# A change to a kernel

A Trainium2 kernel in Tile. Each change is traced through the code before it is run; then its result is given, and at the end why.

## The inputs

From the reference program:

~~~python
D_MODEL = 1024
BATCH = 1
SEQ = 512
DEPTH = 1
D_MIX = D_MODEL
SB_HEADS = 8
SB_HEAD_DIM = 64
SB_WIDTH = SB_HEADS * SB_HEAD_DIM
RW_HEADS = 8
RW_HEAD_DIM = 64
RW_WIDTH = RW_HEADS * RW_HEAD_DIM
LORA_W = 64
LORA_A = 64
LORA_G = 128
RW_IN = 3 * RW_WIDTH + LORA_W + LORA_A + LORA_G
SB_IN = 3 * SB_WIDTH
N_IN = SB_IN + RW_IN
Q_BLOCK = 128
N_GROUPS = 4
EXPERTS_PER_GROUP = 8
N_EXPERTS = N_GROUPS * EXPERTS_PER_GROUP
TOP_K_IN_GROUP = 2
D_EXPERT = 256
RMS_EPS = 1e-6
GN_EPS = 64e-5
HEAD_DIM = 64
A_Q_HEADS = 8
A_KV_HEADS = 2
A_WINDOW = 128
B_GROUPS = ((128, 1), (512, 4), (2048, 16))
B_HEADS_PER_GROUP = 8
A_WIDTH = A_Q_HEADS * HEAD_DIM
B_WIDTH = B_HEADS_PER_GROUP * HEAD_DIM
N_BRANCHES = 2
N_BUCKETS = 32
MAX_DISTANCE = 1024
REL_HEADS = A_Q_HEADS + len(B_GROUPS) * B_HEADS_PER_GROUP
IN_WIDTH = sum(PROJ_SIZES)
EPS = 1e-6
NEG_INF = -1e30
_drawn_inputs = setup_inputs
def setup_inputs(seed=0):
    out = dict(first_inputs(seed))
    for name, value in second_inputs(seed + 1).items():
        if name != "x":
            out[name + "_2"] = value
    return out
def setup_inputs(seed=0):
    import zlib
    import numpy as np
    out = dict(_drawn_inputs(seed))
    spreads = {}
    factors = {'sb_out_g': 3.172,
     'rw_w2': 4.104,
     'rw_a0': 3.041,
     'rw_k_k': 3.72,
     'rw_k_a': 4.116,
     'rw_ln_w': 3.579,
     'rw_ln_b': 4.055,
     'router_grp_b': 6.473,
     'router_exp_b': 5.078,
     'final_norm_g': 2.838,
     'norm_gain_2': 8.0,
     'q_norm_a_2': 8.0,
     'k_norm_a_2': 8.0,
     'q_norm_b_2': 8.0,
     'k_norm_b_2': 8.0,
     'sink_a_2': 8.0,
     'b_merge_2': 8.0}
    for name, (base, spread) in spreads.items():
        noise = np.random.default_rng([zlib.crc32(name.encode()), seed]).standard_normal(out[name].shape)
        drawn = base * np.exp(spread * noise) if base else spread * noise
        out[name] = jnp.asarray(drawn.astype(out[name].dtype))
    for name, factor in factors.items():
        out[name] = (out[name] * factor).astype(out[name].dtype)
    return out
~~~

## The kernel

This version passes the check below. Parts that the changes do not touch are left out, as marked.

~~~python
import math
from contextlib import ExitStack
import numpy as np
import concourse.bass as bass
import concourse.tile as tile
from concourse import mybir
from concourse.masks import make_identity
F = mybir.dt.float32
R = mybir.dt.float32r
BF = mybir.dt.bfloat16
I32 = mybir.dt.int32
AF = mybir.ActivationFunctionType
OP = mybir.AluOpType
AX = mybir.AxisListType
PSUM = bass.MemoryType.PSUM
DRAM = bass.MemoryType.DRAM
S, D = 512, 1024
NT = S // 128
KD = D // 128
N_IN = 3328
# ... lines 21 to 27 stand in the diff
_cols = 0
for _n, _w in (("xmask", 128), ("hind", 8), ("hT", 256), ("e0", 520), ("eye2", 64), ("ustr", 128), ("io512", 512), ("e64", 32), ("tok", 4), ("trash", 8),
                ("i8", 8)):
# ... lines 31 to 33 left out
BIAS = [(128, 128, 384, 1, 1, 0), (64, 64, 256, 1, 1, 512), (64, 0, 128, 4, 1, 896), (64, 0, 128, 4, 4, 1152)]
NVEC = 1408
def buckets():
    oh = np.zeros((33, NVEC), np.float32)
    for hw, off, width, stride, dil, c0 in BIAS:
# ... lines 39 to 49 left out
ROWS = {}
# ... lines 51 to 54 left out
    ROWS[_n] = (_r, _k)
    _r += _k
NROWS = _r
def make_consts():
    c = np.zeros((128, CST_W), np.float32)
    def put(n, a):
        c0, w = CST[n]
# ... lines 62 to 70 left out
    hind = np.zeros((128, 2, 4), np.float32)
# ... lines 72 to 91 left out
def lay(z):
# ... lines 93 to 97 left out
    for n, (_, k) in ROWS.items():
        v = np.asarray(z[n]).reshape(k, -1)
        rows.append(v if v.shape[1] == 128 else np.concatenate([v, v], 1))
    o["prow"] = c(np.concatenate(rows, 0))
    o["w2a2"] = c(np.concatenate([z["rw_w2"][0], z["rw_a2"][0]], 0))
    wi = np.asarray(z["w_in"][0])
# ... lines 104 to 110 stand in the diff
    o["wo_sb"] = c(wo[:512].reshape(4, 128, 4, 256).transpose(2, 1, 0, 3))
    o["wo_rw"] = c(wo[512:].reshape(2, 2, 128, 2, 512).transpose(0, 3, 2, 1, 4))
    w2 = np.asarray(z["w_in_2"][0])
# ... lines 114 to 123 left out
    return bass.AP(tensor=ap.tensor, offset=ap.offset + (n - 1) * ap.ap[-1][0],
                   ap=[*ap.ap[:-1], [-ap.ap[-1][0], n]])
def weave(*gens):
    live = list(gens)
    while live:
        for g in list(live):
            for _ in range(g[1]):
                try:
                    c = next(g[0])
                except StopIteration:
# ... lines 134 to 146 stand in the diff
        self.ctx, self.tc, self.nc, self.a = ctx, tc, tc.nc, a
        self.dbg = dbg or {}
    def pool(self, name, **kw):
        return self.ctx.enter_context(self.tc.tile_pool(name=name, bufs=1, reuse_waits="tile", **kw))
    def dump(self, name, ap, dst=None):
        if name in self.dbg:
            self.nc.sync.dma_start(dst(self.dbg[name]) if dst else self.dbg[name], ap)
    def t(self, pool, name, shape, dt=F, tag=None, bufs=1):
        return pool.tile(shape, dt, name=name, tag=tag or name, bufs=bufs)
    def split(self, src, hi, lo, scale=None):
        nc = self.nc
        if scale is None:
            nc.scalar.activation(hi, src, AF.Copy)
            nc.vector.tensor_tensor(lo, src, hi.bitcast(F), op=OP.subtract)
        else:
            nc.scalar.activation(hi, src, AF.Copy, scale=scale)
            nc.vector.scalar_tensor_tensor(lo, src, scale, hi.bitcast(F), op0=OP.mult, op1=OP.subtract)
# ... lines 164 to 168 left out
    def setup(self):
# ... lines 170 to 175 left out
        self.par = self.t(G, "par", [128, NROWS])
        self.omu = self.t(G, "omu", [128, 14])
        self.h = self.t(G, "hres", [128, NT, D])
        self.PS = self.pool("psum", space=PSUM)
        self.DR = self.pool("dram", space=DRAM)
    def consts(self, pool, first, last):
# ... lines 182 to 188 stand in the diff
    def pc(self, n, j):
        r0, k = ROWS[n]
        return self.par[:, r0 + j:r0 + j + 1]
    def pa(self, name="pa"):
        return self.PS.tile([128, 512], F, name=name, tag="pa", bufs=2)
    def pb(self, name="pb"):
        return self.PS.tile([128, 512], F, name=name, tag="pb", bufs=2)
    def p1(self, name, tag):
        return self.PS.tile([128, 512], F, name=name, tag=tag, bufs=1)
    def bias_vectors(self, el):
        nc, a = self.nc, self.a
        rb = self.t(self.P1, "relb", [33, 32])
# ... lines 201 to 203 left out
        for c0 in range(0, NVEC, 512):
            n = min(512, NVEC - c0)
            oh = el("oh")
# ... lines 207 to 212 left out
    def rsqrt(self, out, ss, scale, eps):
        nc = self.nc
        nc.vector.tensor_scalar(out, ss, scale, eps, op0=OP.mult, op1=OP.add)
        n = 1
        for s in out.shape[1:]:
            n *= s
        e = self.nhalf[:out.shape[0], :n]
        nc.gpsimd.tensor_tensor(out, out, e if len(out.shape) == 2 else e.rearrange("p (a b) -> p a b", b=out.shape[2]),
                                op=OP.pow)
    def phase1(self):
        nc, a = self.nc, self.a
        tt, ts, stt = nc.vector.tensor_tensor, nc.vector.tensor_scalar, nc.vector.scalar_tensor_tensor
        eye = self.ident
        P1 = self.P1 = self.tc.alloc_tile_pool(name="p1", bufs=1, reuse_waits="tile")
# ... lines 227 to 235 stand in the diff
        def dense(jobs):
            nxt = jobs[0][0]()
            for j, (_, run) in enumerate(jobs):
                cur = nxt
                nxt = jobs[j + 1][0]() if j + 1 < len(jobs) else None
                yield from run(*cur)
        def fm(j, sink):
            def run(wh, wl):
                ps = self.pa("u")
# ... lines 245 to 315 stand in the diff
            rk = rbs[hf]
            rn = nb[hf][0:4, :]
# ... lines 318 to 324 stand in the diff
                lerp(ps, 13, xg)
                nc.scalar.activation(xg, xg, AF.Sigmoid)
            def key(j):
                def f(ps):
                    p = 2 * hf + j
                    lerp(ps, 4 + p, kt[j])
                    if j == 1:
                        ssk = self.pb("ssk")
                        for q in range(2):
                            sq = el("sq")
# ... lines 335 to 352 left out
            def elem(p, j):
# ... lines 354 to 360 left out
                al = el("al")
# ... lines 362 to 372 left out
                nc.vector.tensor_copy(pcd[:, p, :], Pd[:, :, 64])
                tt(rqv[p][:, :, 0:64], Pd[:, :, 1:65], ch(r), op=OP.mult)
                kk = el("kk")
# ... lines 376 to 391 stand in the diff
            o = 2 + 6 * hf
            jobs += [fm(o, key(0)), fm(o + 1, key(1)), fm(o + 2, rec(0)), fm(o + 3, val(0)), fm(o + 4, rec(1)), fm(o + 5, val(1))]
            return jobs
        zo = [None] * 4
        def rwkv(hf):
            rw_ = lambda name, shape, dt=F, **kw: self.t(PB, name, shape, dt, **kw)
# ... lines 398 to 400 left out
            tiles = {}
            def chunks():
                for p in pr2:
                    for h in range(2):
                        for c4 in range(2):
                            ps = self.pb("xt")
                            for c in range(4):
                                cc = c4 * 4 + c
                                nc.tensor.matmul(ps[:, c * 128:(c + 1) * 128], bk[p][64 * h:64 * h + 64, cc, :],
                                                 rqv[p][64 * h:64 * h + 64, cc, 0:128], start=True, stop=True)
# ... lines 411 to 444 stand in the diff
                tiles[p] = [bk[p], W]
                for c4 in range(2):
                    ps = self.pb("bkT")
                    for c in range(4):
                        nc.tensor.transpose(ps[:, c * 128:(c + 1) * 128], bk[p][:, c4 * 4 + c, :], eye)
                    nc.scalar.activation(bk[p][:, c4 * 4:c4 * 4 + 4, :], ps.rearrange("p (c t) -> p c t", t=128), AF.Copy)
                    yield CR[2]
                    pq = self.pb("qvT")
                    for c in range(4):
# ... lines 454 to 460 stand in the diff
                    for c in range(4):
                        for h in range(2):
                            cc = c4 * 4 + c
                            nc.tensor.matmul(ps[0:64, (c * 2 + h) * 64:(c * 2 + h + 1) * 64], XT[64:128, p % 2, cc, h, 64:128],
                                             W[64:128, cc, h, 64:128], start=True, stop=True)
                    nc.scalar.activation(W[0:64, c4 * 4:c4 * 4 + 4, :, 64:128],
                                         ps[0:64, :].rearrange("p (c h t) -> p c h t", c=4, h=2), AF.Copy)
                    yield CR[2]
# ... lines 469 to 480 stand in the diff
                for g in range(16):
                    nc.tensor.matmul(pz[32:64, g * 32:(g + 1) * 32], XT[0:32, pp, g // 2, g % 2, 96:128], T0[:, g, :],
# ... lines 483 to 506 left out
                for c in range(NCH):
                    for h in range(2):
                        hs = slice(64 * h, 64 * h + 64)
# ... lines 510 to 512 left out
                p1 = self.pb("prt")
                for c in range(NCH):
                    for h in range(2):
                        hs = slice(64 * h, 64 * h + 64)
                        nc.tensor.matmul(p1[hs, c * 64:(c + 1) * 64], W[0:64, c, h, 0:64], XT[0:64, pp, c, h, 0:64], start=True, stop=True)
                tt(Rt, p1.rearrange("p (c t) -> p c t", t=64), rqv[p][:, :, 0:64], op=OP.add)
                tiles[p] += [Rt, Mt]
                yield CR[3]
            def chain(p):
# ... lines 522 to 529 stand in the diff
                            hs = slice(64 * h, 64 * h + 64)
                            nc.tensor.matmul(pst[hs, c * 64:(c + 1) * 64], BK[:, c, hs], W[:, c, h, 64:128], start=True, stop=(c == 0))
                            if c:
                                nc.tensor.matmul(pst[hs, c * 64:(c + 1) * 64], Mt[hs, c, :], St[hs, c, :], start=False, stop=True)
                        ts(St[:, c + 1, :], pst[:, c * 64:(c + 1) * 64], pcd[:, p, c:c + 1], None, op0=OP.mult)
                    for h in range(2):
                        hs = slice(64 * h, 64 * h + 64)
                        nc.tensor.matmul(po[hs, c * 64:(c + 1) * 64], XT[:, pp, c, h, 0:64], W[:, c, h, 64:128], start=True, stop=(c == 0))
                        if c:
                            nc.tensor.matmul(po[hs, c * 64:(c + 1) * 64], Rt[hs, c, :], St[hs, c, :], start=False, stop=True)
                    yield CR[4]
                O = dd_("O", [128, NCH, 64])
                nc.scalar.activation(O, po.rearrange("p (c t) -> p c t", t=64), AF.Copy)
# ... lines 543 to 549 stand in the diff
                s2 = one("gs2", [128, NCH], bufs=2)
                nc.vector.tensor_reduce(s2, sq, axis=AX.X, op=OP.add)
                self.rsqrt(s2, s2, 1.0 / 64, 64e-5)
                yield CR[4]
                pbn = self.pb("pbn")
                nc.tensor.matmul(pbn, self.c("hT")[32:36, pp * 128:(pp + 1) * 128], nb[hf][32:36, :], start=True, stop=True)
# ... lines 556 to 562 stand in the diff
                        hs = slice(64 * h, 64 * h + 64)
# ... lines 564 to 570 stand in the diff
                tt(y, y, pg, op=OP.mult)
                zo[p] = y
                self.dump(f"orw{p}", y)
                yield CR[4]
            yield from chunks()
            p0, p1 = pr2
            yield from weave((inverse(), 1), (front_a(p0), 1))
            yield from weave((front_b(p0), 1), (front_a(p1), 1))
            yield from weave((front_b(p1), 1), (chain(p0), 1))
            yield from chain(p1)
# ... lines 581 to 587 stand in the diff
                if kh == 0:
                    st[c] = [self.pa("v") for _ in range(2)]
                for i in range(NT):
                    ps = st[c][i // 2][:, (i % 2) * 256:(i % 2) * 256 + 256]
                    for k in range(4):
                        t0 = slice(i * 128, (i + 1) * 128)
                        self.mm3(ps, xh[:, 4 * kh + k, t0], xl[:, 4 * kh + k, t0], wh[:, k, :], wl[:, k, :],
                                 kh == 0 and k == 0 and i % 2 == 0, kh == 1 and k == 3 and i % 2 == 1)
# ... lines 596 to 614 stand in the diff
                nc.scalar.activation(sp[:, 0:N], pz[:, 0:N], AF.Sigmoid, scale=0.125)
                for z, fill in ((sm, 1.0), (sp, 0.0)):
                    d = z[:, N - 128:N]
# ... lines 618 to 620 left out
                nc.gpsimd.memset(I[:, N:N + 1], 1.0)
                nc.vector.tensor_tensor_scan(rev(I[:, 0:N]), rev(sm[:, 0:N]), rev(sm[:, 0:N]), 1.0, op0=OP.mult, op1=OP.bypass)
                tt(sp[:, 0:N], sp[:, 0:N], I[:, 1:N + 1], op=OP.mult)
                st[i, h] = sp
# ... lines 625 to 656 stand in the diff
                    s0(*inst[j])
                if 0 <= j - 1 < n:
# ... lines 659 to 665 stand in the diff
                for i in range(NT):
                    ps = self.pa("wo")
                    for k in range(2):
                        t0 = slice(i * 128, (i + 1) * 128)
# ... lines 670 to 676 stand in the diff
                for i2 in range(2):
                    ps = self.pa("wo")
                    for i1 in range(2):
                        for k in range(4):
                            t0 = slice((2 * i2 + i1) * 128, (2 * i2 + i1 + 1) * 128)
                            self.mm3(ps[:, i1 * 256:(i1 + 1) * 256], oh[:, k, t0], ol[:, k, t0], wh[:, k, :], wl[:, k, :],
# ... lines 683 to 689 stand in the diff
                pass
# ... lines 691 to 727 stand in the diff
        PB.release()
        P1.release()
    def phase2(self):
        nc, a = self.nc, self.a
        P2 = self.tc.alloc_tile_pool(name="p2", bufs=1, reuse_waits="tile")
        P = P2
        t = lambda name, shape, dt=F, **kw: self.t(P, name, shape, dt, **kw)
        tt, ts, red = nc.vector.tensor_tensor, nc.vector.tensor_scalar, nc.vector.tensor_reduce
        wg, wu, wd = (a[n][0] for n in ("exp_w_gate", "exp_w_up", "exp_w_down"))
        EW = {}
        def load_e(e):
            for n, src, c in (("g", wg, 8), ("u", wu, 8), ("d", wd, 2)):
# ... lines 740 to 746 stand in the diff
        for e in range(4):
            load_e(e)
        P = self.tc.alloc_tile_pool(name="p2r", bufs=1, reuse_waits="tile")
        xr = self.DR.tile([512, 1024], F, name="xr")
# ... lines 751 to 759 left out
        rb = t("rb", [128, 36])
        for n, c0, w in (("router_grp_b", 0, 4), ("router_exp_b", 4, 32)):
            src = a[n]
            nc.gpsimd.dma_start(rb[:, c0:c0 + w], bass.AP(tensor=src.tensor, offset=src.offset, ap=[[0, 128], [1, w]]))
        ustr = t("ustrb", [128, 128], BF)
        nc.vector.tensor_copy(ustr, self.c("ustr"))
        ones = t("onesb", [128, 128], BF)
        nc.gpsimd.memset(ones, 1.0)
        xn = []
        ss, rs = t("ss2", [128, NT]), t("rs2", [128, NT])
# ... lines 770 to 777 left out
        xT = t("xnT", [128, 8, 512])
# ... lines 779 to 801 left out
        red(gm, lg, axis=AX.X, op=OP.max)
        eg = t("eg", [128, NT, 4])
        tt(eg, lg, b3(gm, 4), op=OP.subtract)
        nc.scalar.activation(eg, eg, AF.Exp)
        gv = t("gv", [128, NT])
        red(gv, eg, axis=AX.X, op=OP.add)
# ... lines 808 to 813 left out
        red(m1, se, axis=AX.X, op=OP.max)
# ... lines 815 to 817 left out
        red(m2, sf, axis=AX.X, op=OP.max)
        o2 = first(sf, m2, 8, "o2")
        tt(e2, m2, m1, op=OP.subtract)
# ... lines 821 to 841 left out
        red(rj, tmp, axis=AX.X, op=OP.add)
        tt(tmp, Mv, self.c("e64")[:, None, None, :].to_broadcast([128, 2, NT, 32]), op=OP.mult)
        red(bj, tmp, axis=AX.X, op=OP.add)
        ts(ok, rj, 64.0, None, op0=OP.is_lt)
        tt(bj, bj, rj, op=OP.add)
        trash = self.c("trash").rearrange("p (j i) -> p j i", j=2)
        tt(bj, bj, trash, op=OP.subtract)
        tt(bj, bj, ok, op=OP.mult)
        si = t("si", [128, 2, NT], I32)
        tt(si, bj, trash, op=OP.add)
# ... lines 852 to 861 left out
        tt(ok, self.rest, w, op=OP.mult)
# ... lines 863 to 957 left out
        tt = nc.vector.tensor_tensor
        n = nc.values_load(self.nrest[0:1, 0:1], min_val=0, max_val=1024)
        with tc.If(n > 0):
            P = tc.alloc_tile_pool(name="po", bufs=1)
# ... lines 962 to 1003 left out
    def phase3(self):
        nc, a = self.nc, self.a
        tt, ts, red = nc.vector.tensor_tensor, nc.vector.tensor_scalar, nc.vector.tensor_reduce
        P = self.tc.alloc_tile_pool(name="p3", bufs=1, reuse_waits="tile")
        t = lambda name, shape, dt=F, **kw: self.t(P, name, shape, dt, **kw)
        eye = self.ident
# ... lines 1010 to 1013 left out
        src = a["sink_a_2"]
        nc.gpsimd.dma_start(nsink, bass.AP(tensor=src.tensor, offset=src.offset, ap=[[0, 128], [1, 8]]))
        ts(nsink, nsink, -1.0, None, op0=OP.mult)
        ah = t("ah", [128, KD, S], R)
        al = t("al", [128, KD, S], R)
        Q = self.tc.alloc_tile_pool(name="p3n", bufs=1, reuse_waits="tile")
        fg = self.t(Q, "fg", [128, D])
        src = a["final_norm_g"]
        nc.sync.dma_start(fg, bass.AP(tensor=src.tensor, offset=src.offset, ap=[[0, 128], [1, D]]))
        ss, rs = self.t(Q, "ss3", [128, 2, NT]), self.t(Q, "rs3", [128, 2, NT])
        x2d = self.DR.tile([512, 1024], F, name="x2d")
        xs = []
# ... lines 1026 to 1045 left out
        Q = self.tc.alloc_tile_pool(name="p3a", bufs=1, reuse_waits="tile")
# ... lines 1047 to 1049 left out
        def load(src, kd=KD):
# ... lines 1051 to 1053 left out
        tiles = {
            1: lambda z, i: z[:, i * 128:(i + 1) * 128],
            4: lambda z, i: z.rearrange("p (l r) -> p r l", r=4)[:, i, :],
        }
# ... lines 1058 to 1072 left out
        def fm(w, xh, xl, kd, sink):
            for j in range(2):
                wh, wl = wx("wh3", [128, kd, 128]), wx("wl3", [128, kd, 128])
                self.split(w[:, :, j * 128:(j + 1) * 128], wh, wl)
                ps = self.pa("fm")
                for k in range(kd):
                    self.mm3(ps, wh[:, k, :], wl[:, k, :], xh[:, k, :], xl[:, k, :], k == 0, k == kd - 1)
                sink(j, ps)
                yield
# ... lines 1082 to 1352 left out
        def run(*gens):
            for _ in weave(*gens):
                pass
# ... lines 1356 to 1358 left out
        vs, v0, vv, proj = v_b(0)
# ... lines 1360 to 1363 left out
        vs, v0, vv, proj = v_b(1)
# ... lines 1365 to 1370 left out
        Q = self.tc.alloc_tile_pool(name="p3b", bufs=1, reuse_waits="tile")
# ... lines 1372 to 1444 left out
~~~

## The check

Each version is built for the chip and then run in the instruction-level simulator with its race detector on. The run must end, and the outputs must be finite and agree with the reference within bounds. A version can fail by a data race, a semaphore race, a deadlock, NaN or inf, wrong values, a read of memory that it has not written, or a refusal by the build. The simulator fills memory that was never written with NaN and refuses most reads of bytes that still belong to an earlier tile. Tile gives a tile its slot at its first write; tiles of one tag take their slots in the order in which the code first writes them, while other ready work may be reordered; a deadlock over slots is found when the kernel is built.

## Change 1, to the kernel above

~~~diff
--- before.py
+++ after.py
@@ -21,7 +21,7 @@
 RW0 = 1536
 NCH = 8
 CDEC = math.exp(-0.5)
-EL = 8
+EL = 7
 CR = (0.6, 2.7, 0.5, 0.9, 0.9)
 NEG = -1e30
 CST = {}
@@ -104,7 +104,7 @@
     order = [24, 25]
     for hf in range(2):
         order += [16 + 2 * hf, 17 + 2 * hf, 12 + 2 * hf, 20 + 2 * hf, 13 + 2 * hf, 21 + 2 * hf]
-    order += list(range(8))
+    order += [0, 4, 1, 5, 2, 6, 3, 7]
     o["wi"] = c(wi.reshape(8, 128, 26, 128).transpose(2, 1, 0, 3)[order])
     o["wv"] = c(wi[:, 1024:1536].reshape(2, 4, 128, 2, 256).transpose(3, 0, 2, 1, 4))
     wo = np.asarray(z["w_out"][0])
@@ -134,13 +134,15 @@
                     live.remove(g)
                     break
                 yield c
-def mix(main, fill, unit):
+def mix(main, fill):
     credit = 0.0
     for c in main:
-        credit += c or 0.0
-        while credit >= unit:
-            credit -= unit
-            next(fill, None)
+        credit += c
+        while credit > 0:
+            u = next(fill, None)
+            if u is None:
+                break
+            credit -= u
         yield
 class K:
     def __init__(self, ctx, tc, a, dbg=None):
@@ -182,7 +184,7 @@
         c0, c1 = CST[first][0], CST[last][0] + CST[last][1]
         self.c0 = c0
         self.cst = self.t(pool, "cst" + first, [128, c1 - c0])
-        self.nc.scalar.dma_start(self.cst, self.a["consts"][:, c0:c1])
+        return lambda: self.nc.scalar.dma_start(self.cst, self.a["consts"][:, c0:c1])
     def c(self, n):
         c0, w = CST[n]
         return self.cst[:, c0 - self.c0:c0 - self.c0 + w]
@@ -227,9 +229,13 @@
         one = lambda name, shape, dt=F, **kw: self.t(P1, name, shape, dt, **kw)
         xh = one("xh", [128, KD, S], R, tag="b16", bufs=2)
         xl = one("xl", [128, KD, S], R, tag="b16", bufs=2)
-        def wsplit(src, shape):
+        def wload(src, shape):
             w = one("w", list(shape), tag="wr", bufs=2)
             nc.sync.dma_start(w, src)
+            return w
+        def wsplit(src, shape, w=None):
+            if w is None:
+                w = wload(src, shape)
             wh, wl = (one(n, list(shape), R, tag="wx", bufs=4) for n in ("wh", "wl"))
             self.split(w, wh, wl)
             return wh, wl
@@ -245,71 +251,73 @@
                 for k in range(KD):
                     self.mm3(ps, wh[:, k, :], wl[:, k, :], xh[:, k, :], xl[:, k, :], k == 0, k == KD - 1)
                     if k == 3:
-                        yield
+                        yield 2.6
                 sink(ps)
-                yield
+                yield 2.6
             return lambda: wsplit(a["wi"][j], (128, KD, 128)), run
-        self.consts(P1, "xmask", "eye2")
-        rbs = [one(f"rqvbk{hf}", [128, 2, NCH, 320], tag="rb", bufs=2) for hf in range(2)]
+        cst = self.consts(P1, "xmask", "eye2")
         ss, rs = one("ss1", [128, NT]), one("rs1", [128, NT])
-        rsb = one("rsb", [128, 512])
         g2 = one("g2", [128, 512])
         xg = one("xgt", [128, 512])
+        vs = one("vs", [128, NT, 512])
         pcd = one("pcd", [128, 4, NCH])
         nb = [one("nb", [36, 512], bufs=2) for _ in range(2)]
         PB = self.tc.alloc_tile_pool(name="p1b", bufs=1, reuse_waits="tile")
         PE = self.tc.alloc_tile_pool(name="p1e", bufs=1, reuse_waits="tile")
         e_ = lambda name, shape, dt=F, **kw: self.t(PE, name, shape, dt, **kw)
         el = lambda name, shape=(128, 512), dt=F: e_(name, list(shape), dt, tag="el", bufs=EL)
-        xs = one("xs", [128, D], tag="wx", bufs=4)
         rows = el("rows", [NROWS, 128])
         nc.scalar.dma_start(rows, a["prow"])
-        x0 = []
+        for i in range(NT):
+            nc.sync.dma_start(self.h[:, i, :], a["x"][0, i * 128:(i + 1) * 128, :])
+        w0 = wload(a["wi"][0], (128, KD, 128))
+        xT = one("xT", [128, KD, 512], tag="rb", bufs=2)
         for k in range(KD // 2):
-            z = el(f"xT{k}", [128, 512])
-            nc.sync.dma_start(z, a["xT"][128 * k:128 * k + 128])
-            x0.append(z)
+            nc.sync.dma_start(xT[:, 2 * k:2 * k + 2, :], a["xT"][256 * k:256 * k + 256].rearrange("(a p) s -> p a s", p=128))
         ps = self.pb("prow")
         nc.tensor.transpose(ps[:, :NROWS], rows, eye[:NROWS, :NROWS])
         nc.vector.tensor_copy(self.par, ps[:, :NROWS])
         r0, n = ROWS["shift_mu"]
         ts(self.omu, self.par[:, r0:r0 + n], -1.0, 1.0, op0=OP.mult, op1=OP.add)
-        first = fm(0, None)[0]()
-        for k in range(KD):
-            if k >= KD // 2:
-                z = el(f"xT{k}", [128, 512])
-                nc.sync.dma_start(z, a["xT"][128 * k:128 * k + 128])
-                x0.append(z)
-            self.split(x0[k], xh[:, k, :], xl[:, k, :], self.pc("norm_mix_g", k))
-        for i in range(NT):
-            nc.scalar.dma_start(self.h[:, i, :], a["x"][0, i * 128:(i + 1) * 128, :])
+        r0, n = ROWS["rw_k_a"]
+        omka = one("omka", [128, n])
+        ts(omka, self.par[:, r0:r0 + n], -1.0, 1.0, op0=OP.mult, op1=OP.add)
+        xs = one("xs", [128, D], tag="wx", bufs=4)
+        ones = e_("ones", [128, 128])
+        nc.gpsimd.memset(ones, 1.0)
+        dg = el("dg", [128, NT, 128])
+        rsp = self.pb("rsp")
         for i in range(NT):
             nc.scalar.activation(xs, self.h[:, i, :], AF.Square, accum_out=ss[:, i:i + 1])
-        self.rsqrt(rs, ss, 1.0 / D, 1e-6)
-        ones = e_("ones", [128, 128])
-        nc.gpsimd.memset(ones, 1.0)
-        def spread():
-            dg = el("dg", [128, NT, 128])
-            for i in range(NT):
-                ts(dg[:, i, :], eye, rs[:, i:i + 1], None, op0=OP.mult)
-            ps = self.pb("rsp")
-            nc.tensor.matmul(ps, ones, dg.rearrange("p a b -> p (a b)"), start=True, stop=True)
-            nc.vector.tensor_copy(rsb, ps)
+            self.rsqrt(rs[:, i:i + 1], ss[:, i:i + 1], 1.0 / D, 1e-6)
+            ts(dg[:, i, :], eye, rs[:, i:i + 1], None, op0=OP.mult)
+            nc.tensor.matmul(rsp[:, i * 128:(i + 1) * 128], ones, dg[:, i, :], start=True, stop=True)
+        rsb = el("rsb")
+        nc.vector.tensor_copy(rsb, rsp)
+        first = wsplit(None, (128, KD, 128), w0)
+        cst()
+        for k in range(KD):
+            (nc.vector if k % 3 == 2 else nc.gpsimd).tensor_tensor(xT[:, k, :], xT[:, k, :], rsb, op=OP.mult)
+            self.split(xT[:, k, :], xh[:, k, :], xl[:, k, :], self.pc("norm_mix_g", k))
+        rbs = [one(f"rqvbk{hf}", [128, 2, NCH, 320], tag="rb", bufs=2) for hf in range(2)]
         w2a2 = e_("w2a2", [128, 512])
         nc.scalar.dma_start(w2a2, a["w2a2"])
         nc.scalar.dma_start(g2, a["rw_g2"][0])
         ch = lambda z: z.rearrange("p (c t) -> p c t", t=64)
         L = e_("lora", [128, 512])
         hind = self.c("hind").rearrange("p (a b) -> p a b", b=4)
+        hrk = one("hrk", [128, 4, 4])
+        for p in range(4):
+            ts(hrk[:, p, :], hind[:, p % 2, :], self.pc("rw_r_k", p), None, op0=OP.mult)
         rqv, bk = [None] * 4, [None] * 4
         XT = self.h.rearrange("p i f -> p (i f)").rearrange("p (a c h t) -> p a c h t", a=2, c=NCH, h=2)
         msk = self.c("xmask")
         def lerp(ps, j, out, view=lambda z: z):
             u = el("u", [128, 520])
             nc.gpsimd.memset(u[:, 0:1], 0.0)
-            tt(u[:, 1:513], ps, rsb, op=OP.mult)
+            nc.scalar.activation(u[:, 1:513], ps, AF.Copy)
             y = el("y")
-            nc.scalar.activation(y, u[:, 1:513], AF.Copy, scale=self.omu[:, j:j + 1])
+            nc.scalar.activation(y, ps, AF.Copy, scale=self.omu[:, j:j + 1])
             stt(out, view(u[:, 0:512]), self.pc("shift_mu", j), view(y), op0=OP.mult, op1=OP.add)
         def rw_dense(hf):
             kt = [e_(f"kt{j}", [128, 512], tag="kt", bufs=2) for j in range(2)]
@@ -318,7 +326,6 @@
             jobs = []
             r_ = {}
             def lora_w(ps):
-                spread()
                 lerp(ps, 12, L)
                 nc.scalar.activation(L[0:64, :], L[0:64, :], AF.Tanh)
             def lora_g(ps):
@@ -376,16 +383,17 @@
                 stt(kk, k, self.pc("rw_k_k", p), rnb, op0=OP.mult, op1=OP.mult)
                 tt(rqv[p][:, :, 64:128], Pd[:, :, 0:64], ch(kk), op=OP.mult)
                 Pi = decay(1.0)
-                tt(kk, al, kk, op=OP.mult)
+                gt = nc.gpsimd.tensor_tensor
+                gt(kk, al, kk, op=OP.mult)
                 tt(bk[p][:, :, 0:64], Pi[:, :, 1:65], ch(kk), op=OP.mult)
-                ts(al, al, -1.0, self.pc("rw_k_a", p), op0=OP.add, op1=OP.mult)
-                stt(al, al, 1.0, k, op0=OP.add, op1=OP.mult)
-                tt(bk[p][:, :, 64:128], Pi[:, :, 1:65], ch(al), op=OP.mult)
-                stt(k, r, self.pc("rw_r_k", p), al, op0=OP.mult, op1=OP.mult)
+                nc.scalar.activation(al, al, AF.Identity, scale=self.pc("rw_k_a", p), bias=omka[:, p:p + 1])
+                gt(al, al, k, op=OP.mult)
+                gt(bk[p][:, :, 64:128], Pi[:, :, 1:65], ch(al), op=OP.mult)
+                gt(k, r, al, op=OP.mult)
                 if j == 1:
                     bsp = self.pb("bsp")
                     for q in range(2):
-                        nc.tensor.matmul(bsp[32:36, :], hind[:, q, :], kt[q], start=(q == 0), stop=(q == 1))
+                        nc.tensor.matmul(bsp[32:36, :], hrk[:, 2 * hf + q, :], kt[q], start=(q == 0), stop=(q == 1))
                     nc.vector.tensor_copy(nb[hf][32:36, :], bsp[32:36, :])
             if hf == 0:
                 jobs += [(lambda: first, fm(0, lora_w)[1]), fm(1, lora_g)]
@@ -411,34 +419,38 @@
                             tt(XT[:, p % 2, c4 * 4:c4 * 4 + 4, h, :], ps.rearrange("p (c t) -> p c t", t=128),
                                msk[:, None, :].to_broadcast([128, 4, 128]), op=OP.mult)
                             yield CR[0]
-            ad = self.DR.tile([2, 32, 32, 32], F, name=f"ad{hf}")
-            td = self.DR.tile([2, 32, 32, 32], F, name=f"td{hf}")
             def inverse():
+                X8 = rw_("T", [128, 2048])
+                AL = X8[:, 0:1024].rearrange("p (t s) -> p t s", s=32)
+                TT = X8[:, 1024:1536].rearrange("p (i t) -> p i t", t=32)
+                pr = X8[:, 1536:2048].rearrange("p (i t) -> p i t", t=32)
+                full = X8[64:128, 0:1024].rearrange("p (i t) -> p i t", t=32)
+                T2 = X8[0:64, :].rearrange("p (g t) -> p g t", t=64)
+                blk = XT.rearrange("p a c h t -> p (a c h) t")
                 for b in range(2):
-                    nc.sync.dma_start(ad[b].rearrange("g s t -> s g t"),
-                                      XT[32 * b:32 * b + 32, :, :, :, 64 + 32 * b:96 + 32 * b].rearrange("s a c h t -> s (a c h) t"))
-                AL = rw_("AL", [128, 32, 32], tag="T", bufs=2)
-                TP = rw_("TP", [128, 2, 16, 32], tag="T", bufs=2)
-                TT, pr = TP[:, 0], TP[:, 1]
+                    bs = slice(32 * b, 32 * b + 32)
+                    nc.vector.transpose(AL[bs], blk[bs, :, 64 + 32 * b:96 + 32 * b].rearrange("s g t -> s t g"))
                 nc.gpsimd.memset(TT, 0.0)
-                TTf, ALf = TT.rearrange("p i t -> p (i t)"), AL.rearrange("p i t -> p (i t)")
                 for e in range(2):
-                    es = slice(64 * e, 64 * e + 64)
-                    nc.scalar.dma_start(AL[es], ad.rearrange("b g s t -> (b g) s t"))
-                    z = TTf[es]
+                    z = X8[64 * e:64 * e + 64, 1024:1536]
                     nc.gpsimd.memset(bass.AP(tensor=z.tensor, offset=z.offset + e, ap=[z.ap[0], [34, 16]]), 1.0)
-                nc.gpsimd.memset(bass.AP(tensor=ALf.tensor, offset=ALf.offset, ap=[ALf.ap[0], [33, 32]]), 1.0)
+                nc.scalar.activation(X8[64:128, 0:1024], X8[0:64, 0:1024], AF.Copy)
                 yield CR[1]
-                for t in range(1, 32):
-                    n2 = (t + 1) // 2
-                    prod = pr[:, 0:n2, 0:t + 1]
-                    tt(prod, TT[:, 0:n2, 0:t + 1], AL[:, None, 0:t + 1, t].to_broadcast([128, n2, t + 1]), op=OP.mult)
-                    nc.vector.tensor_reduce(TT[:, 0:n2, t], prod, axis=AX.X, op=OP.add)
-                    if t % 4 == 0:
+                for u in range(31):
+                    n = u // 2 + 1
+                    z = pr[:, 0:n, u + 1:32]
+                    tt(z, TT[:, 0:n, u:u + 1].to_broadcast([128, n, 31 - u]), AL[:, None, u + 1:32, u].to_broadcast([128, n, 31 - u]), op=OP.mult)
+                    tt(TT[:, 0:n, u + 1:32], TT[:, 0:n, u + 1:32], z, op=OP.add)
+                    if u % 4 == 3:
                         yield CR[1]
-                tv = td.rearrange("b g (s e) t -> e (b g) s t", e=2)
-                for e in range(2):
-                    (nc.sync if e else nc.scalar).dma_start(tv[e], TT[64 * e:64 * e + 64])
+                fv = full.rearrange("p (i e) t -> p i e t", e=2)
+                nc.scalar.activation(fv[:, :, 0, :], TT[0:64], AF.Copy)
+                nc.vector.tensor_copy(fv[:, :, 1, :], TT[64:128])
+                for b in range(2):
+                    nc.vector.transpose(T2[32 * b:32 * b + 32, :, 32 * b:32 * b + 32].rearrange("s g t -> s t g"),
+                                        full[32 * b:32 * b + 32].rearrange("g i t -> g t i"))
+                nc.gpsimd.memset(T2[32:64, :, 0:32], 0.0)
+                tiles["T"] = T2.rearrange("p (a c h) t -> p a c h t", a=2, h=2)
                 yield CR[1]
             def front_a(p):
                 W = rw_(f"W{p % 2}", [128, NCH, 2, 128])
@@ -454,7 +466,7 @@
                         nc.tensor.transpose(pq[:, c * 128:(c + 1) * 128], rqv[p][:, c4 * 4 + c, 64:192], eye)
                     pqv = pq.rearrange("p (c h t) -> p c h t", c=4, h=2)
                     nc.scalar.activation(W[0:64, c4 * 4:c4 * 4 + 4, :, 0:64], pqv[0:64], AF.Copy)
-                    nc.vector.tensor_copy(W[64:128, c4 * 4:c4 * 4 + 4, :, 64:128], pqv[64:128])
+                    nc.scalar.activation(W[64:128, c4 * 4:c4 * 4 + 4, :, 64:128], pqv[64:128], AF.Copy)
                     yield CR[2]
                 for c4 in range(2):
                     ps = self.pb("bv")
@@ -469,12 +481,7 @@
             def front_b(p):
                 pp = p % 2
                 BK, W = tiles[p]
-                T = rw_("T", [64, NCH, 2, 64], tag="T", bufs=2)
-                nc.gpsimd.memset(T[32:64, :, :, 0:32], 0.0)
-                for b in range(2):
-                    (nc.sync if b else nc.scalar).dma_start(T[32 * b:32 * b + 32, :, :, 32 * b:32 * b + 32].rearrange("s c h t -> s (c h) t"),
-                                                            td[b, 16 * pp:16 * pp + 16].rearrange("g s t -> s g t"))
-                yield CR[3]
+                T = tiles["T"][:, pp]
                 T0 = dd_("T0", [32, 16, 32])
                 nc.vector.transpose(T0, T[0:32, :, :, 0:32].rearrange("s c h t -> s (c h) t"))
                 pz = self.pb("pz")
@@ -522,8 +529,8 @@
                 pp = p % 2
                 BK, W, Rt, Mt = tiles[p]
                 St = cc_("St")
-                po = self.p1("po", ("po", "pw")[pp])
-                pst = self.p1("pst", ("pst", "so")[pp])
+                po = self.p1("po", "po")
+                pst = self.p1("pst", "pst")
                 for c in range(NCH):
                     if c < NCH - 1:
                         for h in range(2):
@@ -543,7 +550,7 @@
                 st = one("gst", [128, NCH], bufs=2)
                 nc.vector.tensor_reduce(st, O, axis=AX.X, op=OP.add)
                 ts(st, st, 1.0 / 64, None, op0=OP.mult)
-                tt(O, O, st[:, :, None].to_broadcast([128, NCH, 64]), op=OP.subtract)
+                nc.gpsimd.tensor_tensor(O, O, st[:, :, None].to_broadcast([128, NCH, 64]), op=OP.subtract)
                 yield CR[4]
                 sq = cc_("osq")
                 nc.scalar.activation(sq, O, AF.Square)
@@ -556,7 +563,7 @@
                 bv = cc_("bvo").rearrange("p c t -> p (c t)")
                 tt(ch(bv), ch(pbn), rqv[p][:, :, 128:192], op=OP.mult)
                 yield CR[4]
-                tt(O, O, s2[:, :, None].to_broadcast([128, NCH, 64]), op=OP.mult)
+                nc.gpsimd.tensor_tensor(O, O, s2[:, :, None].to_broadcast([128, NCH, 64]), op=OP.mult)
                 ps = self.pb("oT")
                 for c in range(NCH):
                     for h in range(2):
@@ -564,7 +571,7 @@
                         nc.tensor.matmul(ps[hs, c * 64:(c + 1) * 64], O[hs, c, :], eye[hs, hs], start=True, stop=True)
                 y = rw_("zo", [128, 512], bufs=4)
                 ts(y, ps, self.pc("rw_ln_w", p), self.pc("rw_ln_b", p), op0=OP.mult, op1=OP.add)
-                tt(y, y, bv, op=OP.add)
+                nc.gpsimd.tensor_tensor(y, y, bv, op=OP.add)
                 yield CR[4]
                 pg = self.pb("pg")
                 nc.tensor.matmul(pg, g2[:, p * 128:(p + 1) * 128], xg, start=True, stop=True)
@@ -581,7 +588,7 @@
         sb_ = lambda name, shape, dt=F, **kw: self.t(SB, name, shape, dt, **kw)
         def sink_qk(j):
             def f(ps):
-                tt(qk[:, j, :], ps, rsb, op=OP.mult)
+                nc.scalar.activation(qk[:, j, :], ps, AF.Copy)
             return f
         def vjob(c, kh, st):
             def run(wh, wl):
@@ -596,19 +603,19 @@
                     if i % 2:
                         for m in (i - 1, i) if kh else ():
                             nc.scalar.activation(vs[:, m, c * 256:(c + 1) * 256], st[c][i // 2][:, (m % 2) * 256:(m % 2) * 256 + 256],
-                                                 AF.Copy, scale=rs[:, m:m + 1])
-                        yield
+                                                 AF.Copy)
+                        yield 2.6
             return lambda: wsplit(a["wv"][c, kh], (128, 4, 256)), run
-        od = self.DR.tile([512, 512], F, name="od")
-        def sb():
-            inst = [(i, h) for i in range(NT) for h in range(8)]
+        oT = [None] * 4
+        def sb(p):
+            inst = [(i, h) for i in range(NT) for h in range(2)]
             st = {}
-            s2_ = lambda name, shape=(128, 512): sb_(name, list(shape), tag="s2", bufs=8)
+            s2_ = lambda name, shape=(128, 512): sb_(name, list(shape), tag="s2", bufs=7)
             def s0(i, h):
                 N = 128 * (i + 1)
-                hs = slice(64 * (h % 2), 64 * (h % 2) + 64)
-                pz = self.p1("sbz", ("po", "pst")[h % 2])
-                nc.tensor.matmul(pz[:, 0:N], qk[hs, h // 2, i * 128:(i + 1) * 128], qk[hs, 4 + h // 2, 0:N], start=True, stop=True)
+                hs = slice(64 * h, 64 * h + 64)
+                pz = self.p1("sbz", "pw")
+                nc.tensor.matmul(pz[:, 0:N], qk[hs, 2 * p, i * 128:(i + 1) * 128], qk[hs, 2 * p + 1, 0:N], start=True, stop=True)
                 sm = s2_("sm")
                 nc.scalar.activation(sm[:, 0:N], pz[:, 0:N], AF.Sigmoid, scale=-0.125)
                 sp = s2_("sp")
@@ -625,32 +632,38 @@
             def s1(i, h):
                 N = 128 * (i + 1)
                 sp = st[i, h]
-                pw = self.p1("sbw", "pw")
+                pw = self.pb("sbw")
                 for b in range(i + 1):
                     nc.tensor.transpose(pw[:, b * 128:(b + 1) * 128], sp[:, b * 128:(b + 1) * 128], eye)
                 wt = s2_("wt")
                 nc.scalar.activation(wt[:, 0:N], pw[:, 0:N], AF.Copy)
                 st[i, h] = wt
             def s2(i, h):
-                if h == 0:
+                if (i, h) == (0, 0):
                     st["o"] = self.p1("sbo", "so")
                 po, wt = st["o"], st.pop((i, h))
+                o = slice((2 * i + h) * 64, (2 * i + h) * 64 + 64)
+                c0 = (2 * p + h) * 64
                 for b in range(i + 1):
-                    nc.tensor.matmul(po[:, h * 64:(h + 1) * 64], wt[:, b * 128:(b + 1) * 128], vs[:, b, h * 64:(h + 1) * 64],
-                                     start=(b == 0), stop=(b == i))
-                if h < 7:
-                    return
+                    nc.tensor.matmul(po[:, o], wt[:, b * 128:(b + 1) * 128], vs[:, b, c0:c0 + 64], start=(b == 0), stop=(b == i))
+            def fin0():
+                on = s2_("on")
+                nc.scalar.activation(on, st["o"], AF.Copy)
                 sq = s2_("sbsq")
-                nc.scalar.activation(sq, po, AF.Square)
+                nc.scalar.activation(sq, on, AF.Square)
                 q2 = sb_("sbs", [128, 8], bufs=2)
                 nc.vector.tensor_reduce(q2, sq.rearrange("p (h t) -> p h t", t=64), axis=AX.X, op=OP.add)
-                on = sb_("onb", [128, 512], bufs=2)
-                nc.scalar.activation(on, po, AF.Copy)
                 self.rsqrt(q2, q2, 1.0 / 64, 1e-6)
                 ov = on.rearrange("p (h t) -> p h t", t=64)
-                tt(ov, ov, q2[:, :, None].to_broadcast([128, 8, 64]), op=OP.mult)
-                nc.gpsimd.dma_start(od[i * 128:(i + 1) * 128, :], on)
-                self.dump(f"osb{i}", on)
+                nc.gpsimd.tensor_tensor(ov, ov, q2[:, :, None].to_broadcast([128, 8, 64]), op=OP.mult)
+                st["on"] = on
+            def fin1():
+                ps = self.pb("obT")
+                for i in range(NT):
+                    nc.tensor.transpose(ps[:, i * 128:(i + 1) * 128], st["on"][:, i * 128:(i + 1) * 128], eye)
+                oT[p] = sb_(f"oT{p}", [128, 512])
+                nc.scalar.activation(oT[p], ps, AF.Copy, scale=self.pc("sb_out_g", p))
+                self.dump(f"osb{p}", oT[p])
             n = len(inst)
             for j in range(n + 2):
                 if j < n:
@@ -659,7 +672,12 @@
                     s1(*inst[j - 1])
                 if 0 <= j - 2 < n:
                     s2(*inst[j - 2])
-                yield
+                yield 0.45 * (inst[min(j, n - 1)][0] + 1)
+            fin0()
+            yield 1.0
+            yield 1.0
+            fin1()
+            yield 0.5
         oh = ol = None
         def wo_rows(hf, c):
             def run(wh, wl):
@@ -670,7 +688,7 @@
                         self.mm3(ps, oh[:, 4 + 2 * hf + k, t0], ol[:, 4 + 2 * hf + k, t0], wh[:, k, :], wl[:, k, :], k == 0, k == 1)
                     o = slice(c * 512, (c + 1) * 512)
                     tt(self.h[:, i, o] if hf else acc[:, i, o], acc[:, i, o], ps, op=OP.add)
-                    yield
+                    yield 1.3
             return lambda: wsplit(a["wo_rw"][hf, c], (128, 2, 512)), run
         def wo_sb(c):
             def run(wh, wl):
@@ -683,7 +701,7 @@
                                      k == 0, k == 3)
                     o = acc[:, 2 * i2:2 * i2 + 2, c * 256:(c + 1) * 256]
                     tt(o, o, ps.rearrange("p (i n) -> p i n", i=2), op=OP.add)
-                    yield
+                    yield 2.6
             return lambda: wsplit(a["wo_sb"][c], (128, 4, 256)), run
         def run(g):
             for _ in g:
@@ -691,37 +709,35 @@
         for n, _ in enumerate(dense(rw_dense(0))):
             if n == 8:
                 self.bias_vectors(el)
-        fill = dense(rw_dense(1))
-        r0 = rwkv(0)
-        run(mix(r0, fill, 2.6))
+        def fill_0():
+            vst = {}
+            yield from dense([vjob(c, kh, vst) for c in range(2) for kh in range(2)])
+            yield from dense(rw_dense(1))
+        fill = fill_0()
+        run(mix(rwkv(0), fill))
         run(fill)
         PE.release()
         SB = self.tc.alloc_tile_pool(name="p1s", bufs=1, reuse_waits="tile")
-        vs = sb_("vs", [128, NT, 512])
-        vst = {}
-        run(dense([vjob(c, kh, vst) for c in range(2) for kh in range(2)]))
         qk = one("qk", [128, 8, 512], tag="rb", bufs=2)
-        fill = dense([fm(14 + j, sink_qk(j)) for j in range(8)])
-        r1 = rwkv(1)
-        run(mix(r1, fill, 2.6))
+        def fill_1():
+            for p in range(5):
+                gens = []
+                if p < 4:
+                    gens.append((dense([fm(14 + 2 * p + j, sink_qk(2 * p + j)) for j in range(2)]), 1))
+                if p:
+                    gens.append((sb(p - 1), 3))
+                yield from weave(*gens)
+        fill = fill_1()
+        run(mix(rwkv(1), fill))
         run(fill)
-        run(sb())
         oh = one("oh", [128, KD, S], R, tag="b16", bufs=2)
         ol = one("ol", [128, KD, S], R, tag="b16", bufs=2)
         acc = one("acc", [128, NT, D], tag="rb", bufs=2)
         nc.scalar.dma_start(acc, a["x"][0].rearrange("(i p) f -> p i f", p=128))
         for p in range(4):
             self.split(zo[p], oh[:, 4 + p, :], ol[:, 4 + p, :])
-        onb = []
-        for i in range(NT):
-            z = sb_("onr", [128, 512], tag="s2", bufs=8)
-            nc.scalar.dma_start(z, od[i * 128:(i + 1) * 128, :])
-            onb.append(z)
         for p in range(4):
-            ps = self.p1("obT", ("po", "pst", "pw", "so")[p])
-            for i in range(NT):
-                nc.tensor.transpose(ps[:, i * 128:(i + 1) * 128], onb[i][:, p * 128:(p + 1) * 128], eye)
-            self.split(ps, oh[:, p, :], ol[:, p, :], self.pc("sb_out_g", p))
+            self.split(oT[p], oh[:, p, :], ol[:, p, :])
         run(dense([wo_rows(0, 0), wo_rows(0, 1)] + [wo_sb(c) for c in range(4)] + [wo_rows(1, 0), wo_rows(1, 1)]))
         self.dump("h1", self.h, lambda d: d.rearrange("(i p) f -> p i f", p=128))
         SB.release()
@@ -740,7 +756,7 @@
                 w = P2.tile([128, c, 2048 // c], F, name=f"e{n}{e}", tag="ew", bufs=12)
                 nc.sync.dma_start(w, src[e].rearrange("(p c) f -> p c f", c=c))
                 EW[n, e] = w
-        self.consts(P2, "ustr", "i8")
+        self.consts(P2, "ustr", "i8")()
         gf = t("gf", [128, 8])
         tb = t("tb", [128, 16, 2])
         ti = t("ti", [128, 16], I32)
~~~

### Trace

1. Inventory, in diff order.
 - `EL` 8→7: slots of tag "el".
 - `order` tail: rows 14–21 of `wi` become q0,k0,q1,k1,…
 - `mix`: credit paid from what `fill` yields.
 - `consts` returns a lambda; `wload` split from `wsplit`; `fm` yields 2.6.
 - `vs` moves to P1; `rsb` becomes an "el" tile; `xT` takes tag "rb".
 - Startup: norm applied to `xT` before the split; new `omka`, `hrk`.
 - `lerp` copies PSUM unscaled.
 - `elem`: GpSimd products, Identity activation, `hrk` in `bsp`.
 - `inverse`: DRAM tiles `ad`, `td` gone; one tile `X8` with views; `front_b` reads `tiles["T"]`.
 - `chain`: tags po/pst only; several ops go to GpSimd.
 - `sink_qk`, `vjob`: no scale.
 - `sb(p)`: PSUM tags pw, pb, so; "s2" 8→7; `od` gone, `oT` new.
 - `fill_0`, `fill_1`; the output split reads `oT`.

2. Weight order. `order += [0, 4, 1, 5, 2, 6, 3, 7]`, and `qk[:, j, :]` comes from `fm(14+j)`. For p=0, `qk[hs, 2*p]` is block 0 (q) and `2*p+1` is block 4 (k). For p=3 the blocks are 3 and 7. This is the old pairing `h//2`, `4+h//2`, so it is consistent.

3. `consts`. Is `self.cst` read before its load? `cst()` stands before the k loop; the first printed reads are `hind` for `hrk` and `msk`, both later. The transpose of `rows` uses `eye`, which is `self.ident`. Phase 2 adds the call `()`. Closed.

4. Startup norm. The load gives xT[p, 2k+a] = row 256k+128a+p, i.e. feature block 2k+a. `rsp` gets four single matmuls into disjoint column ranges of one bank, each with start=True; clearing bits leaves data, per the Trainium skill's PSUM page, so all four survive. `ones`ᵀ times diag(rs) puts rs[token] on every partition. Then xT·rsb, times gain in `split`. Every printed consumer drops its scale: `lerp`, `sink_qk`, `vjob`. No factor is applied twice or lost.

5. Tag "rb", two slots, in first-write order: xT (slot A), rbs[0] (B), rbs[1] (A, after the last split of xT), qk (B, after rwkv(0)), acc (A, after rwkv(1)). rbs[1] is first written in `rw_dense(1)`, long after the splits; qk is written in `fill_1`, after rwkv(0) is traced to its end. No cycle. Tag "wx": `xs`, then wh and wl, four slots. `w0` takes "wr" once and is consumed by `first`.

6. `elem`. Old: ((al−1)·ka+1)·k. New: al·ka + (1−ka), then times k; equal, with `omka` = 1−ka. The `rw_r_k` factor moves into `hrk[:, p] = hind[:, p % 2]·r_k(p)`, read at p=2·hf+q, so p%2=q. kt[q] holds r·al. The sum over partitions is the same. The GpSimd operands al, kk, k, bk, Pi are SBUF tiles as far as printed; r and Pi are made in left-out lines.

7. `inverse`, loading. Transposing for each t the block (s,g) gives AL[32b+g, t, s] = XT[32b+s, g, 64+32b+t]. Partitions 0–63 are filled and the ScalarE copy fills 64–127. Input and output shapes are both [32,32,32].
 Loop: u=0, n=1: z = T[i=0, 0]·A[0,t], t=1..31. For e=1 the row is 1 and T[1,0]=0, harmless. u=15: n=8, rows 0..15, columns 16..31. u=30: n=16, one column. Rows r≤u need i≤(u−e)/2, which n=u//2+1 covers. T[r,u] is complete when u is reached. The old code used a diagonal of 1 in AL; the new ranges t>u never touch it, so dropping that memset costs nothing.

8. `inverse`, unloading. `full` lies on X8[64:128, 0:1024], over AL's second copy; that copy's last read is u=30, and the accesses are in one tile, so Tile orders them. Row 2i+e comes from TT[64e:64e+64]: both halves are written. T2 covers partitions 0–63, all 2048 columns, over AL, TT and pr there. Does T2's first transpose destroy TT[0:64] before the ScalarE copy reads it? That is a tracked overlap within the tile, with the copy traced earlier. The transposes read partitions 64–127 and write 0–63, so in and out are disjoint. Result T2[32b+s, g, 32b+t] = T[s,t]. The lower-left block gets the zero memset. The upper-right was not written by the old front part either; its filling is in left-out lines. View a,c,h: `[:, pp]` is 16 groups, matching `td[b, 16*pp:...]`. `tiles["T"]` is set before `front_b` because the weave of `inverse` ends first.

9. PSUM tags. `vjob` holds both "pa" slots from kh=0 through kh=1, now inside `mix` with rwkv(0). Does rwkv take "pa"? Printed lines use pb, po, pst; 483–506 are left out. rw_dense(1) takes "pa" only after the v jobs. rwkv(1) with `sb`: chain holds po, pst; sb holds pw, so. Shared "pb" tiles are each written and drained between two yields (`sbw`, `obT`, `bkT`, `pbn`, `oT`, `pg`), so the two slots never wait on an unwritten reader. chain(p0) and chain(p1) run one after the other.

10. `sb`. `so` receives group (i,h) at column (2i+h)·64; last is 7·64=448..511. Each group closes before the next start. `fin0` follows all sixteen groups, since the loop runs to n+2. Transposing block i gives [(h d), tokens]; the gain per partition p matches the old scale. "s2" live peak: wt(j−2), sp(j−1), sm, sp and possibly I: five of seven.

11. `mix`. `credit += c` would raise on a bare yield in rwkv; every printed rwkv yield is a CR value. Fill items printed are numbers, and `None` only ends the inner loop. `run(fill)` drains the rest before `PE.release()`.

12. "el" with seven slots. Printed peak in `elem` is about r, al, Pd, kk and a decay tile; the exact count rests on left-out lines. Space: P1 gains 8 KiB of vs and loses 2 of rsb, PE loses about 2, and SB falls by about 6; the total cannot be formed.

13. Weighing. No printed line gives a fault. The riskiest new access is T2 over TT and AL in `X8`; `tiles["T"]` after the traced copies, with tile-level tracking, closes it. What remains is the seven "el" slots and about 4 KiB more space, in unseen lines. The forecast is a pass.

Verdict before the run: it passes the check (chance of passing: 77 in 100).

### Result

The version passed the check.

## Why change 1 passed

A near version was refused by the build:

~~~text
ValueError: I-144: Engine Pool is invalid for TensorScalarPtr instruction. Must be DVE. A scalar_tensor_tensor runs only on the Vector engine (DVE), and the compiler refuses the program. Use nc.vector.scalar_tensor_tensor
  line 1451, in kernel: K(ctx, tc, args).all()
  line 1434, in all: self.phase1()
  line 294, in phase1: (nc.vector if k % 3 == 2 else nc.gpsimd).scalar_tensor_tensor(
~~~

From that version to this one (the hunks that bear on the fault; 7 others are left out):

~~~diff
--- before.py
+++ after.py
@@ -291,8 +295,9 @@
         rsb = el("rsb")
         nc.vector.tensor_copy(rsb, rsp)
+        first = wsplit(None, (128, KD, 128), w0)
+        cst()
         for k in range(KD):
-            (nc.vector if k % 3 == 2 else nc.gpsimd).scalar_tensor_tensor(
-                xT[:, k, :], xT[:, k, :], self.pc("norm_mix_g", k), rsb, op0=OP.mult, op1=OP.mult)
-            self.split(xT[:, k, :], xh[:, k, :], xl[:, k, :])
+            (nc.vector if k % 3 == 2 else nc.gpsimd).tensor_tensor(xT[:, k, :], xT[:, k, :], rsb, op=OP.mult)
+            self.split(xT[:, k, :], xh[:, k, :], xl[:, k, :], self.pc("norm_mix_g", k))
         rbs = [one(f"rqvbk{hf}", [128, 2, NCH, 320], tag="rb", bufs=2) for hf in range(2)]
         w2a2 = e_("w2a2", [128, 512])
@@ -302,4 +307,7 @@
         L = e_("lora", [128, 512])
         hind = self.c("hind").rearrange("p (a b) -> p a b", b=4)
+        hrk = one("hrk", [128, 4, 4])
+        for p in range(4):
+            ts(hrk[:, p, :], hind[:, p % 2, :], self.pc("rw_r_k", p), None, op0=OP.mult)
         rqv, bk = [None] * 4, [None] * 4
         XT = self.h.rearrange("p i f -> p (i f)").rearrange("p (a c h t) -> p a c h t", a=2, c=NCH, h=2)
@@ -376,15 +384,15 @@
                 tt(rqv[p][:, :, 64:128], Pd[:, :, 0:64], ch(kk), op=OP.mult)
                 Pi = decay(1.0)
-                gt, gs = nc.gpsimd.tensor_tensor, nc.gpsimd.scalar_tensor_tensor
+                gt = nc.gpsimd.tensor_tensor
                 gt(kk, al, kk, op=OP.mult)
                 tt(bk[p][:, :, 0:64], Pi[:, :, 1:65], ch(kk), op=OP.mult)
-                nc.scalar.activation(al, al, AF.Identity, scale=self.pc("rw_k_a", p), bias=nka[:, p:p + 1])
-                gs(al, al, 1.0, k, op0=OP.add, op1=OP.mult)
+                nc.scalar.activation(al, al, AF.Identity, scale=self.pc("rw_k_a", p), bias=omka[:, p:p + 1])
+                gt(al, al, k, op=OP.mult)
                 gt(bk[p][:, :, 64:128], Pi[:, :, 1:65], ch(al), op=OP.mult)
-                gs(k, r, self.pc("rw_r_k", p), al, op0=OP.mult, op1=OP.mult)
+                gt(k, r, al, op=OP.mult)
                 if j == 1:
                     bsp = self.pb("bsp")
                     for q in range(2):
-                        nc.tensor.matmul(bsp[32:36, :], hind[:, q, :], kt[q], start=(q == 0), stop=(q == 1))
+                        nc.tensor.matmul(bsp[32:36, :], hrk[:, 2 * hf + q, :], kt[q], start=(q == 0), stop=(q == 1))
                     nc.vector.tensor_copy(nb[hf][32:36, :], bsp[32:36, :])
             if hf == 0:
@@ -412,32 +420,36 @@
                                msk[:, None, :].to_broadcast([128, 4, 128]), op=OP.mult)
                             yield CR[0]
-            ad = self.DR.tile([2, 32, 32, 32], F, name=f"ad{hf}")
-            td = self.DR.tile([2, 32, 32, 32], F, name=f"td{hf}")
             def inverse():
+                X8 = rw_("T", [128, 2048])
+                AL = X8[:, 0:1024].rearrange("p (t s) -> p t s", s=32)
+                TT = X8[:, 1024:1536].rearrange("p (i t) -> p i t", t=32)
+                pr = X8[:, 1536:2048].rearrange("p (i t) -> p i t", t=32)
+                full = X8[64:128, 0:1024].rearrange("p (i t) -> p i t", t=32)
+                T2 = X8[0:64, :].rearrange("p (g t) -> p g t", t=64)
+                blk = XT.rearrange("p a c h t -> p (a c h) t")
                 for b in range(2):
-                    nc.sync.dma_start(ad[b].rearrange("g s t -> s g t"),
-                                      XT[32 * b:32 * b + 32, :, :, :, 64 + 32 * b:96 + 32 * b].rearrange("s a c h t -> s (a c h) t"))
-                AL = rw_("AL", [128, 32, 32], tag="T", bufs=2)
-                TP = rw_("TP", [128, 2, 16, 32], tag="T", bufs=2)
-                TT, pr = TP[:, 0], TP[:, 1]
+                    bs = slice(32 * b, 32 * b + 32)
+                    nc.vector.transpose(AL[bs], blk[bs, :, 64 + 32 * b:96 + 32 * b].rearrange("s g t -> s t g"))
                 nc.gpsimd.memset(TT, 0.0)
-                TTf, ALf = TT.rearrange("p i t -> p (i t)"), AL.rearrange("p i t -> p (i t)")
                 for e in range(2):
-                    es = slice(64 * e, 64 * e + 64)
-                    nc.scalar.dma_start(AL[es], ad.rearrange("b g s t -> (b g) s t"))
-                    z = TTf[es]
+                    z = X8[64 * e:64 * e + 64, 1024:1536]
                     nc.gpsimd.memset(bass.AP(tensor=z.tensor, offset=z.offset + e, ap=[z.ap[0], [34, 16]]), 1.0)
-                nc.gpsimd.memset(bass.AP(tensor=ALf.tensor, offset=ALf.offset, ap=[ALf.ap[0], [33, 32]]), 1.0)
+                nc.scalar.activation(X8[64:128, 0:1024], X8[0:64, 0:1024], AF.Copy)
                 yield CR[1]
-                for t in range(1, 32):
-                    n2 = (t + 1) // 2
-                    prod = pr[:, 0:n2, 0:t + 1]
-                    tt(prod, TT[:, 0:n2, 0:t + 1], AL[:, None, 0:t + 1, t].to_broadcast([128, n2, t + 1]), op=OP.mult)
-                    nc.vector.tensor_reduce(TT[:, 0:n2, t], prod, axis=AX.X, op=OP.add)
-                    if t % 4 == 0:
+                for u in range(31):
+                    n = u // 2 + 1
+                    z = pr[:, 0:n, u + 1:32]
+                    tt(z, TT[:, 0:n, u:u + 1].to_broadcast([128, n, 31 - u]), AL[:, None, u + 1:32, u].to_broadcast([128, n, 31 - u]), op=OP.mult)
+                    tt(TT[:, 0:n, u + 1:32], TT[:, 0:n, u + 1:32], z, op=OP.add)
+                    if u % 4 == 3:
                         yield CR[1]
-                tv = td.rearrange("b g (s e) t -> e (b g) s t", e=2)
-                for e in range(2):
-                    (nc.sync if e else nc.scalar).dma_start(tv[e], TT[64 * e:64 * e + 64])
+                fv = full.rearrange("p (i e) t -> p i e t", e=2)
+                nc.scalar.activation(fv[:, :, 0, :], TT[0:64], AF.Copy)
+                nc.vector.tensor_copy(fv[:, :, 1, :], TT[64:128])
+                for b in range(2):
+                    nc.vector.transpose(T2[32 * b:32 * b + 32, :, 32 * b:32 * b + 32].rearrange("s g t -> s t g"),
+                                        full[32 * b:32 * b + 32].rearrange("g i t -> g t i"))
+                nc.gpsimd.memset(T2[32:64, :, 0:32], 0.0)
+                tiles["T"] = T2.rearrange("p (a c h) t -> p a c h t", a=2, h=2)
                 yield CR[1]
             def front_a(p):
~~~

The version holds, and the near version shows one place where it could have broken: which instruction forms go to the Pool engine. The message gives the rule: a scalar_tensor_tensor "runs only on the Vector engine (DVE)". The near version issued `(nc.vector if k % 3 == 2 else nc.gpsimd).scalar_tensor_tensor(` on `xT`, and also had `gt, gs = nc.gpsimd.tensor_tensor, nc.gpsimd.scalar_tensor_tensor` with two `gs` calls in `elem`. The build stopped at the first of these, so the refusal of the `gs` calls was not run. The printed hunk in `inverse` is a separate change and has no part in the refusal.

The printed lines of the passing version issue no scalar_tensor_tensor on Pool; their arithmetic there is `tensor_tensor`, beside memsets and DMAs. `tensor_tensor(xT[:, k, :], xT[:, k, :], rsb, op=OP.mult)` multiplies by `rsb`, and the gain goes into `self.split(..., self.pc("norm_mix_g", k))`, whose scaled branch uses ScalarE for `hi` and `nc.vector.scalar_tensor_tensor` for `lo`. In `elem`, the 1 that was added moves into the bias: `omka` is 1 − ka, so al·ka + (1 − ka) followed by `gt(al, al, k, op=OP.mult)` gives the same product. The factor `rw_r_k` moves into `hrk`, which the `bsp` matmul uses at `2 * hf + q`, so it still weights each partition before the sum.

No Pool operand printed here is in PSUM; `rsb` is an SBUF copy of `rsp`.

On a chip. No chip run of this version is shown, and a pass in the simulator leaves that open.

The trace in hindsight. The forecast was right. Steps 4 and 6 decided the arithmetic, but step 6 checked the Pool calls only for memory ("SBUF tiles as far as printed") and never asked which instruction forms Pool accepts, the rule that refused the near version.

False in step 10: "all sixteen groups". `inst = [(i, h) for i in range(NT) for h in range(2)]` has 4 · 2 = 8 entries, and the last one lies at column 7·64, so `fin0` follows eight groups. The conclusion stands, since the loop still runs to n+2.

The result settles step 12's open doubts, the seven "el" slots and the space, and step 9's unseen "pa" use. Steps 8, 9, 11 and 12 rested partly on left-out lines.

To carry over. When elementwise work moves to the Pool engine, check the instruction form as well as the operands' memory: a scalar_tensor_tensor is refused there, so it stays on the Vector engine, or its scalar factor is folded into another operation without changing the result.
